# A change to a kernel

A Trainium2 kernel in Tile. Each change is traced through the code before it is run; then its result is given, and at the end why.

## The inputs

From the reference program:

~~~python
D_MODEL = 2048
BATCH = 1
SEQ = 256
DEPTH = 1
DEC_BATCH = 8
DEC_SEQ = 4
PAST_LEN = 2048
PAGE_SIZE = 128
HEAD_DIM = 64
N_RWKV_HEADS = D_MODEL // HEAD_DIM
D_RWKV = N_RWKV_HEADS * HEAD_DIM
D_DECAY_LORA = max(32, int(round(1.8 * D_MODEL ** 0.5 / 32)) * 32)
D_A_LORA = max(32, int(round(1.8 * D_MODEL ** 0.5 / 32)) * 32)
D_GATE_LORA = max(32, int(round(0.6 * D_MODEL ** 0.8 / 32)) * 32)
R_COLS = 3 * D_RWKV + D_DECAY_LORA + D_A_LORA + D_GATE_LORA
N_Q_HEADS = D_MODEL // HEAD_DIM
N_KV_HEADS = 8
GQA_GROUP = N_Q_HEADS // N_KV_HEADS
D_SWA = N_Q_HEADS * HEAD_DIM
D_KV = N_KV_HEADS * HEAD_DIM
WINDOW = 128
BLOCK = WINDOW
D_FF = 4 * D_MODEL
C_IN = R_COLS + D_SWA + 2 * D_KV + 2 * D_MODEL
RWKV_SPLITS = (D_RWKV, 2 * D_RWKV, 3 * D_RWKV, 3 * D_RWKV + D_DECAY_LORA, 3 * D_RWKV + D_DECAY_LORA + D_A_LORA)
IN_SPLITS = (R_COLS, R_COLS + D_SWA, R_COLS + D_SWA + D_KV, R_COLS + D_SWA + 2 * D_KV, R_COLS + D_SWA + 2 * D_KV + D_MODEL)
RMS_EPS = 1e-5
def setup_inputs(seed: int = 0) -> dict:
    key = jax.random.key(seed)
    ks = jax.random.split(key, 26)
    nrm = jax.random.normal
    f32 = jnp.float32
    L = DEPTH
    return {
        'x_prompt': nrm(ks[0], (BATCH, SEQ, D_MODEL), f32),
        'x_sample': nrm(ks[1], (DEC_BATCH, DEC_SEQ, D_MODEL), f32),
        'state_shift': nrm(ks[2], (L, DEC_BATCH, R_COLS), f32),
        'state_wkv': 0.5 * nrm(ks[3], (L, DEC_BATCH, N_RWKV_HEADS, HEAD_DIM, HEAD_DIM), f32),
        'cache_k_win': nrm(ks[4], (L, DEC_BATCH, WINDOW, N_KV_HEADS, HEAD_DIM), f32),
        'cache_v_win': nrm(ks[5], (L, DEC_BATCH, WINDOW, N_KV_HEADS, HEAD_DIM), f32),
        'norm_mix_w': 1.0 + 0.02 * nrm(ks[6], (L, D_MODEL), f32),
        'w_in': nrm(ks[7], (L, D_MODEL, C_IN), f32) * D_MODEL ** -0.5,
        'tshift_mu': jax.random.uniform(ks[8], (L, R_COLS), f32),
        'w0': jax.random.uniform(ks[9], (L, D_RWKV), f32, -6.0, 0.0),
        'w_lora': 0.5 * nrm(ks[10], (L, D_DECAY_LORA, D_RWKV), f32) * D_DECAY_LORA ** -0.5,
        'a0': 0.1 * nrm(ks[11], (L, D_RWKV), f32),
        'a_lora': 0.5 * nrm(ks[12], (L, D_A_LORA, D_RWKV), f32) * D_A_LORA ** -0.5,
        'g_lora': nrm(ks[13], (L, D_GATE_LORA, D_RWKV), f32) * D_GATE_LORA ** -0.5,
        'k_k': 0.85 + 0.05 * nrm(ks[14], (L, D_RWKV), f32),
        'k_a': 1.0 + 0.05 * nrm(ks[15], (L, D_RWKV), f32),
        'r_k': 0.1 * nrm(ks[16], (L, N_RWKV_HEADS, HEAD_DIM), f32),
        'ln_x_w': 1.0 + 0.02 * nrm(ks[17], (L, D_RWKV), f32),
        'ln_x_b': 0.02 * nrm(ks[18], (L, D_RWKV), f32),
        'attn_sinks': nrm(ks[19], (L, N_Q_HEADS), f32),
        'w_out': nrm(ks[20], (L, D_MODEL, D_MODEL), f32) * D_MODEL ** -0.5,
        'norm_mlp_w': 1.0 + 0.02 * nrm(ks[21], (L, D_MODEL), f32),
        'w_up': nrm(ks[22], (L, D_MODEL, D_FF), f32) * D_MODEL ** -0.5,
        'w_down': nrm(ks[23], (L, D_FF, D_MODEL), f32) * D_FF ** -0.5,
        'norm_final_w': 1.0 + 0.02 * nrm(ks[24], (D_MODEL,), f32),
    }
def setup_inputs(seed=0):
    import zlib
    import numpy as np
    out = dict(_drawn_inputs(seed))
    spreads = {}
    factors = {'ln_x_w': 8.0,
     'ln_x_b': 21.437,
     'norm_mlp_w': 3.145,
     'norm_final_w': 7.963,
     'attn_sinks': 4.55}
    for name, (base, spread) in spreads.items():
        noise = np.random.default_rng([zlib.crc32(name.encode()), seed]).standard_normal(out[name].shape)
        drawn = base * np.exp(spread * noise) if base else spread * noise
        out[name] = jnp.asarray(drawn.astype(out[name].dtype))
    for name, factor in factors.items():
        out[name] = (out[name] * factor).astype(out[name].dtype)
    return out
~~~

## The kernel

This version passes the check below. Parts that the changes do not touch are left out, as marked.

~~~python
from contextlib import ExitStack
from types import SimpleNamespace
import numpy as np
import concourse.bass as bass
import concourse.tile as tile
from concourse import mybir
F32 = mybir.dt.float32
F32R = mybir.dt.float32r
AF = mybir.ActivationFunctionType
ALU = mybir.AluOpType
AX = mybir.AxisListType
PSUM = bass.MemoryType.PSUM
DRAM = bass.MemoryType.DRAM
D = 2048
KT = D // 128
NS, NP = 32, 256
NT = NS + NP
NB, TS = 8, 4
NCH, C = 4, 64
GP = 2
NG = KT // GP
FF = 8192
RC = 6592
W = 128
RMS_EPS = 1e-5
GN_EPS = 64e-5
NU = 18 * GP
C1 = -0.5 * float(np.exp(-0.5))
BIG = 1e30
SIDE_STEPS = 3
QW = (64, 128, 192, 192)
QK = (0, 0, 0, 64)
QO = (0, 64, 192, 384)
LATE = 12
ATT_PACE = [(0, 1, 0, 0, 0, 0, 0)] + [(0, 1, 0, 1, 0, 1, 0)] * 11 + [(0,) * 7] * 4
HEADS = [(2 * (ct // 4) + h) * 4 + ct % 4 for ct in range(KT) for h in range(2)]
CPERM = np.concatenate([np.arange(h * 64, h * 64 + 64) for h in HEADS])
def _col_tiles():
    cols, idx = [], {}
    def add(name, c):
        idx[name] = len(cols)
        cols.append(c)
# ... lines 43 to 58 left out
COLS, TIX = _col_tiles()
MU_TILES = [f"r{c}" for c in range(KT)] + [f"k{c}" for c in range(KT)] + [f"v{c}" for c in range(KT)] + ["dw", "da", "dg0", "dg1"]
MU_IX = {n: i for i, n in enumerate(MU_TILES)}
VEC = ["w0", "a0", "k_k", "k_a", "r_k", "ln_x_w", "ln_x_b", "norm_mix_w", "norm_mlp_w", "norm_final_w"]
# ... lines 63 to 72 left out
    out["smask"] = np.concatenate([same & (sp < tp), same & (sp <= tp)], 1)
    out["sel"] = (p % 64)[:, None] == 32 + tp
    out["bmask"] = (sp // 4 == np.arange(8)[None, :])
    m = np.ones(300)
    m[0:40:5] = 0
    m[40::65] = 0
    out["scmask"] = np.broadcast_to(m, (128, 300))
    q = (p % 64)[:, None]
    d = np.concatenate([q + 64 * min(b, 2) - np.arange(QW[b])[None, :] for b in range(4)], 1).astype(np.float64)
    out["pdist"] = np.where((d >= 0) & (d <= 128), d, BIG)
    head = (2 * (np.arange(KT) // 4)[None, :] + (p // 64)[:, None]) * 4 + (np.arange(KT) % 4)[None, :]
    out["nslope"] = -(2.0 ** (-8.0 * (head + 1.0) / 32))
    sb = np.zeros((4, 128, 2, 160))
    for kvp in range(4):
        for r in range(128):
            b4, kv2, g, t = r // 32, (r // 16) % 2, (r // 4) % 4, r % 4
            slope = 2.0 ** (-8.0 * ((2 * kvp + kv2) * 4 + g + 1.0) / 32)
            for hb in range(2):
                b = hb * 4 + b4
                dist = 128 + t - np.arange(128)
                sb[kvp, r, hb, :128] = np.where((dist >= 0) & (dist <= 128), -slope * dist, -BIG)
                for b2 in range(8):
                    for t2 in range(4):
                        ok = b2 == b and t2 <= t
                        sb[kvp, r, hb, 128 + b2 * 4 + t2] = -slope * (t - t2) if ok else -BIG
    ip = np.zeros((128, 11, 32))
    for q in range(3):
        for r in range(11):
            if 3 * r + q < 32:
                ip[q * NU:(q + 1) * NU, r, 3 * r + q] = 1
    out["ipat"] = ip.reshape(128, 352)
    mats, off, o = [], {}, 0
    for k, a in out.items():
        off[k] = (o, a.shape[1])
        o += a.shape[1]
        mats.append(np.asarray(a, np.float32))
    return np.concatenate(mats, 1), off, sb.astype(np.float32).reshape(4, 128, 320)
CONST, COFF, SBIAS = _consts()
class Builder:
    def __init__(self, ctx, tc, io):
        self.ctx, self.tc, self.nc, self.io = ctx, tc, tc.nc, io
    def pool(self, name, bufs=1, space=None, ctx=None, side="left"):
        kw = {"reuse_waits": "tile", "side": side} if space is None else {"space": space}
        return (ctx or self.ctx).enter_context(self.tc.tile_pool(name=name, bufs=bufs, **kw))
    def load(self, dst, src):
        self.tc.keep_in_program_order(self.nc.sync.dma_start(out=dst, in_=src))
    def split(self, dst_hi, dst_lo, src, scale=None):
        nc = self.nc
        if scale is None:
            nc.scalar.copy(out=dst_hi, in_=src)
            nc.vector.tensor_tensor(out=dst_lo, in0=src, in1=dst_hi, op=ALU.subtract)
        else:
            nc.scalar.activation(out=dst_hi, in_=src, func=AF.Copy, scale=scale)
            nc.vector.scalar_tensor_tensor(out=dst_lo, in0=src, scalar=scale, in1=dst_hi, op0=ALU.mult, op1=ALU.subtract)
    def weights(self, src):
        nc = self.nc
        self.nw += 1
        wraw, whi, wlo = (p[self.nw % len(p)] for p in (self.wraw, self.whi, self.wlo))
        raw = wraw.tile([128, 1024], F32, name="raw")
        nc.sync.dma_start(out=raw, in_=src)
        hi = whi.tile([128, 1024], F32R, name="whi")
        lo = wlo.tile([128, 1024], F32R, name="wlo")
        self.split(hi, lo, raw)
        return hi, lo
    def dense(self, src, x, kts=range(KT), pre=None, m=128):
        nc = self.nc
        ps = self.ps_mm.tile([128, 512], F32, name="mm")
        if m < 128:
            nc.vector.memset(ps[m:128, :NT], 0.0)
        for i in range(0, len(kts), 8):
            whi, wlo = pre[i // 8] if pre else self.weights(src[i // 8])
            for k in range(8):
                a = whi[:, k * 128:k * 128 + m]
                hi, lo = x(kts[i + k])
                nc.tensor.matmul(ps[:m, :NT], lhsT=a, rhs=hi, start=(i + k == 0), stop=False)
                nc.tensor.matmul(ps[:m, :NT], lhsT=a, rhs=lo, start=False, stop=False)
            for k in range(8):
                nc.tensor.matmul(ps[:m, :NT], lhsT=wlo[:, k * 128:k * 128 + m], rhs=x(kts[i + k])[0],
                                 start=False, stop=(i + k == len(kts) - 1))
        return ps[:, :NT]
    def xin(self, kt):
        return self.xhi[:, kt, :], self.xlo[:, kt, :]
    def lora(self, parts, out=None):
        nc = self.nc
        ps = self.ps_lo.tile([128, 512], F32, name="lo")
        n = len(parts)
        for i, (a, b, hi, lo) in enumerate(parts):
            nc.tensor.matmul(ps[:, :NT], lhsT=a, rhs=hi, start=(i == 0), stop=False)
            nc.tensor.matmul(ps[:, :NT], lhsT=a, rhs=lo, start=False, stop=False)
            nc.tensor.matmul(ps[:, :NT], lhsT=b, rhs=hi, start=False, stop=(i == n - 1))
        return ps[:, :NT]
    def colsum(self, x, lhsT):
        ps = self.ps_lo.tile([128, 512], F32, name="lo")
        self.nc.tensor.matmul(ps[:, :NT], lhsT=lhsT, rhs=x, start=True, stop=True)
        return ps[:, :NT]
    def rstd(self, ps, tmp, out):
        nc = self.nc
        nc.vector.tensor_scalar(out=tmp, in0=ps, scalar1=1.0 / D, scalar2=RMS_EPS, op0=ALU.mult, op1=ALU.add)
        nc.scalar.activation(out=tmp, in_=tmp, func=AF.Sqrt)
        nc.vector.reciprocal(out=out, in_=tmp)
    def build(self):
        nc, io = self.nc, self.io
        self.const = self.pool("const")
        self.nw = 0
        self.wraw = [self.pool("wraw", 4)]
        self.whi = [self.pool("whi", 2)]
        self.wlo = [self.pool("wlo", 2)]
        self.act = self.pool("act")
        self.ps_mm = self.pool("ps_mm", 2, PSUM)
        self.ps_lo = self.pool("ps_lo", 1, PSUM)
        self.ps_gr = self.pool("ps_gr", 2, PSUM)
        self.ps_ch = self.pool("ps_ch", 2, PSUM)
        self.ps_y = self.pool("ps_y", 1, PSUM)
        self.dram = self.pool("scr", 1, DRAM)
        vec = self.const.tile([128, len(VEC), KT], F32, name="vec")
        nc.sync.dma_start(out=vec, in_=io["vec"])
        self.v = {n: vec[:, i, :] for i, n in enumerate(VEC)}
        self.ones = self.const.tile([128, 128], F32, name="ones")
        nc.gpsimd.memset(self.ones, 1.0)
        nc.scalar.activation(out=self.ones[:, 0:1], in_=self.ones[:, 0:1], func=AF.Square)
        self.cst = self.const.tile([128, CONST.shape[1]], F32, name="cst")
        self.c = {k: self.cst[:, o:o + n] for k, (o, n) in COFF.items()}
        self.xhi = self.act.tile([128, KT, NT], F32R, name="xhi")
        self.xlo = self.act.tile([128, KT, NT], F32R, name="xlo")
        self.mixd = self.dram.tile([KT, 128, NT], F32, name="mixd")
        self.ybd = self.dram.tile([KT, 128, NT], F32, name="ybd")
        with ExitStack() as p1, ExitStack() as ph:
            self.phase1(p1, ph)
        self.phase2()
    def phase1(self, c1, ph):
        nc, io = self.nc, self.io
        p1 = self.p1 = self.pool("p1", 1, ctx=c1)
        ewc, atc = ExitStack(), ExitStack()
        nmu = len(MU_TILES)
        v = self.v
        self.ew = self.pool("ew", 1, ctx=ewc, side="right")
        self.mu = self.ew.tile([128, nmu], F32, name="mu")
        self.omu = self.ew.tile([128, nmu], F32, name="omu")
        self.ss = self.ew.tile([128, nmu, 9], F32, name="ss")
        self.pe = [self.ew.tile([128, 297], F32, name=f"pe{i}") for i in range(2)]
        for t in self.pe:
            nc.gpsimd.memset(t[:, 0:1], 0.0)
        nc.sync.dma_start(out=self.mu, in_=io["mu"])
        self.lhi = p1.tile([128, 4, NT], F32R, name="lhi")
        self.llo = p1.tile([128, 4, NT], F32R, name="llo")
        self.at = self.pool("at", 1, ctx=atc, side="right")
        self.vt = self.at.tile([128, 5, 128], F32, name="vt")
        nc.gpsimd.memset(self.vt[:, 2:5, :], 0.0)
        with ExitStack() as st:
            xp = self.pool("xin", 1, ctx=st)
            x = xp.tile([128, KT, NT], F32, name="x")
            shi = xp.tile([128, KT, NT], F32R, name="shi")
            slo = xp.tile([128, KT, NT], F32R, name="slo")
            rstd = xp.tile([128, NT], F32, name="rstd")
            acc = xp.tile([128, 2, NT], F32, name="acc")
            pss = self.ps_lo.tile([128, 512], F32, name="lo")
            win4 = io["win"][TIX["dw"]:TIX["dw"] + 4].rearrange("t a p (k c) -> a p t k c", k=8)
            pz = [pool.tile([128, 512], F32, name=n)[:, :NT] for pool, n in ((self.ps_gr, "gr"), (self.ps_gr, "gr"), (self.ps_ch, "ch"), (self.ps_ch, "ch"))]
            def arrive(q):
                two = slice(2 * q, 2 * q + 2)
                for kt in (2 * q, 2 * q + 1):
                    w = v["norm_mix_w"][:, kt:kt + 1]
                    if kt % 2:
                        nc.vector.tensor_scalar(out=shi[:, kt, :], in0=x[:, kt, :], scalar1=w, scalar2=None, op0=ALU.mult)
                    else:
                        nc.scalar.activation(out=shi[:, kt, :], in_=x[:, kt, :], func=AF.Copy, scale=w)
                    nc.vector.scalar_tensor_tensor(out=slo[:, kt, :], in0=x[:, kt, :], scalar=w, in1=shi[:, kt, :], op0=ALU.mult, op1=ALU.subtract)
                sq = acc if q == 2 else xp.tile([128, 2, NT], F32, name="xsq", bufs=2)
# ... lines 241 to 246 left out
            def fetch(q):
                nc.sync.dma_start(out=x[:, 2 * q:2 * q + 2, :], in_=io["xT"][:, 2 * q:2 * q + 2, :])
            AHEAD = 2
            for q in range(AHEAD):
                fetch(q)
            for q in range(8):
                k2 = 2 * (q % 4)
                raw = self.wraw[0].tile([128, 4, 2, 128], F32, name="raw")
# ... lines 255 to 262 left out
                whi = self.whi[0].tile([128, 4, 2, 128], F32R, name="whi")
                wlo = self.wlo[0].tile([128, 4, 2, 128], F32R, name="wlo")
# ... lines 265 to 279 left out
            def rescale(kts):
                for kt in kts:
                    w = v["norm_mix_w"][:, kt:kt + 1]
                    if kt % 2:
                        nc.vector.scalar_tensor_tensor(out=x[:, kt, :], in0=x[:, kt, :], scalar=w, in1=pss[:, :NT], op0=ALU.mult, op1=ALU.mult)
                        self.split(self.xhi[:, kt, :], self.xlo[:, kt, :], x[:, kt, :])
                    else:
                        nc.gpsimd.tensor_tensor(out=x[:, kt, :], in0=x[:, kt, :], in1=rstd, op=ALU.mult)
                        self.split(self.xhi[:, kt, :], self.xlo[:, kt, :], x[:, kt, :], scale=w)
            def mid(i):
                z = self.shift(pz[i], ("dw", "da", "dg0", "dg1")[i], "ta", rstd)
                if i == 0:
                    nc.scalar.activation(out=z, in_=z, func=AF.Tanh)
                elif i > 1:
                    nc.scalar.activation(out=z, in_=z, func=AF.Tanh, scale=0.5)
                    nc.vector.tensor_scalar(out=z, in0=z, scalar1=0.5, scalar2=0.5, op0=ALU.mult, op1=ALU.add)
                self.split(self.lhi[:, i, :], self.llo[:, i, :], z)
            self.xcur, self.fac = lambda kt: (shi[:, kt, :], slo[:, kt, :]), rstd
            att = self.chained([self.attention(g) for g in range(4)])
            early = lambda n: self.dense(io["win"][TIX[n + "0"]], self.xcur)
            self.early = {}
            ps = early("k")
            mid(0)
            mid(1)
            rescale(range(2))
            self.early["k"] = self.shift(ps, "k0", "kx", rstd)
            ps = early("v")
            rescale(range(2, 6))
            self.early["v"] = self.shift(ps, "v0", "vx", rstd)
            ps = early("r")
            rescale(range(6, 10))
            self.early["r"] = self.shift(ps, "r0", "rx", rstd)
            next(att)
            rescale(range(10, 14))
            mid(2)
            next(att)
            rescale(range(14, KT))
            mid(3)
            self.xcur, self.fac = self.xin, None
        self.gp = self.pool("gp", 1, ctx=ph)
        self.fin = self.pool("fin", 1, ctx=ph)
        der = p1.tile([128, 4, KT], F32, name="der")
        self.hw0, self.ha0, self.hka, self.oka = (der[:, i, :] for i in range(4))
        nc.vector.tensor_scalar(out=self.hw0, in0=v["w0"], scalar1=0.5, scalar2=None, op0=ALU.mult)
        nc.vector.tensor_scalar(out=self.ha0, in0=v["a0"], scalar1=0.5, scalar2=None, op0=ALU.mult)
        nc.vector.tensor_scalar(out=self.hka, in0=v["k_a"], scalar1=0.5, scalar2=None, op0=ALU.mult)
        nc.vector.tensor_scalar(out=self.oka, in0=v["k_a"], scalar1=-0.5, scalar2=1.0, op0=ALU.mult, op1=ALU.add)
        self.sinks = p1.tile([128, KT], F32, name="sinks")
        nc.sync.dma_start(out=self.sinks, in_=io["sinks"])
        self.srow = p1.tile([128, 4], F32, name="srow")
        nc.sync.dma_start(out=self.srow, in_=io["srow"])
        self.qbd = self.at.tile([128, NB, 32], F32, name="qbd")
        nc.gpsimd.memset(self.qbd, 0.0)
        self.qz = [self.at.tile([128, 4, 2, 64], F32, name=f"qz{i}") for i in range(2)]
        for t in self.qz:
            nc.gpsimd.memset(t, 0.0)
        self.Ss = self.at.tile([128, 2, 256], F32, name="Ss")
        nc.gpsimd.memset(self.Ss[:, :, 160:256], 0.0)
        self.GR = [p1.tile([128, 2, NCH, C], F32, name=f"GR{i}") for i in range(4)]
        for t in self.GR:
            nc.gpsimd.memset(t[64:128, 0], 0.0)
            nc.gpsimd.memset(t[0:64, 1], 0.0)
        self.YS = [p1.tile([128, GP, 2, 64], F32, name=f"YS{i}") for i in range(2)]
        self.DiM = [p1.tile([128, 2, NS], F32, name=f"DiM{i}") for i in range(2)]
        self.EM = [p1.tile([128, 2, 40], F32, name=f"EM{i}") for i in range(2)]
        self.cbd = p1.tile([128, GP, 2, 64], F32, name="cbd")
        for t in self.YS + self.DiM + self.EM + [self.cbd]:
            nc.gpsimd.memset(t, 0.0)
        self.att_done = -1
        side = []
        G = None
        for ct in range(KT):
            if ct % GP == 0:
                G = self.group_begin(ct // GP)
            for i, _ in enumerate(self.pair(G, ct % GP)):
                self.advance(side, SIDE_STEPS)
                for _ in range(ATT_PACE[ct][i]):
                    next(att, None)
            if ct % GP == GP - 1:
                last = ct >= LATE
                side += [(self.chain(G), -1), (self.finish(G, last), 4 if last else ct // 4)]
            if 1 <= ct <= 4:
                flat = lambda t: t.rearrange("t b d -> (t b d)").rearrange("(a c) -> a c", a=16)
                self.load(flat(io["o_vws"][ct - 1]), flat(io["cv"][ct - 1, TS:W]))
        nc.sync.dma_start(out=io["o_shift"], in_=self.ss)
        self.tga = {}
        def gate(ct):
            ps = self.dense(io["win"][TIX[f"ga{ct}"]], self.xin)
            self.tga[ct] = self.fin.tile([128, NT], F32, name="tga", bufs=KT - LATE)
            nc.scalar.activation(out=self.tga[ct], in_=ps, func=AF.Tanh, scale=0.5)
            self.advance(side, SIDE_STEPS)
        late = iter(range(LATE, KT))
        for n, _ in enumerate(att):
            self.advance(side, SIDE_STEPS)
            if n >= 9 and n < 11:
                gate(next(late))
        atc.close()
        ewc.close()
        xm = self.pool("xm", 1, side="right")
        self.h = xm.tile([128, KT, NT], F32, name="h")
        self.mhi = xm.tile([128, 8, NT], F32R, name="mhi")
        self.mlo = xm.tile([128, 8, NT], F32R, name="mlo")
        for q in range(0, 8, 2):
            nc.sync.dma_start(out=self.h[:, q:q + 2, :], in_=self.mixd[q:q + 2].rearrange("c p t -> p c t"))
        for half, ct in enumerate(late):
            gate(ct)
            for i in range(half * 4, half * 4 + 4):
                self.split(self.mhi[:, i, :], self.mlo[:, i, :], self.h[:, i, :], scale=0.5)
        for q in range(8, KT, 2):
            nc.sync.dma_start(out=self.h[:, q:q + 2, :], in_=io["xT"][:, q:q + 2, :])
        self.att_done = 4
        for q in range(0, 8, 2):
            nc.sync.dma_start(out=self.h[:, q:q + 2, :], in_=io["xT"][:, q:q + 2, :])
        for ct in list(range(8, KT)) + list(range(8)):
            ps = self.dense(io["wout"][ct, 0:1], lambda kt: (self.mhi[:, kt, :], self.mlo[:, kt, :]), range(8))
            nc.vector.tensor_tensor(out=self.h[:, ct, :], in0=self.h[:, ct, :], in1=ps, op=ALU.add)
            self.advance(side, SIDE_STEPS)
        for ct in range(8, LATE):
            self.split_mixed(ct, self.xhi[:, ct, :], self.xlo[:, ct, :])
        while side:
            self.advance(side, 1)
    def split_mixed(self, ct, hi, lo, t=None):
        if t is None:
            t = self.fin.tile([128, NT], F32, name="ybr", bufs=1)
            self.nc.sync.dma_start(out=t, in_=self.mixd[ct])
        self.split(hi, lo, t, scale=0.5)
    @staticmethod
    def chained(gens):
        for g in gens:
            for _ in g:
                yield 0
    def advance(self, side, n):
        for _ in range(n):
            for i, (gen, need) in enumerate(side):
                if need > self.att_done:
                    continue
                if next(gen, 1) == 1:
                    side.pop(i)
                break
    def shift(self, ps, name, tag, rstd=None):
        nc = self.nc
        i = MU_IX[name]
        pe = self.pe[i % 2]
        pes = pe[:, 257:297].rearrange("p (b f) -> p b f", f=5)
        nc.scalar.copy(out=pes[:, :, 0], in_=self.ss[:, i, 1:9])
        b4 = lambda t: t[:, 0:NS].rearrange("p (b t) -> p b t", t=TS)
        o = self.ew.tile([128, NT], F32, name=tag)
        bt = self.ew.tile([128, NT], F32, name="bt")
        omu = self.omu[:, i:i + 1]
        if rstd is None:
            nc.scalar.copy(out=pes[:, :, 1:5], in_=b4(ps))
            nc.scalar.copy(out=pe[:, 1:257], in_=ps[:, NS:NT])
            nc.scalar.activation(out=bt, in_=ps, func=AF.Copy, scale=omu)
        else:
            nc.vector.tensor_tensor(out=pes[:, :, 1:5], in0=b4(ps), in1=b4(rstd), op=ALU.mult)
            nc.vector.tensor_tensor(out=pe[:, 1:257], in0=ps[:, NS:NT], in1=rstd[:, NS:NT], op=ALU.mult)
            nc.scalar.activation(out=b4(bt), in_=pes[:, :, 1:5], func=AF.Copy, scale=omu)
            nc.scalar.activation(out=bt[:, NS:NT], in_=pe[:, 1:257], func=AF.Copy, scale=omu)
        mu = self.mu[:, i:i + 1]
        nc.vector.scalar_tensor_tensor(out=b4(o), in0=pes[:, :, 0:4], scalar=mu, in1=b4(bt), op0=ALU.mult, op1=ALU.add)
        nc.vector.scalar_tensor_tensor(
            out=o[:, NS:NT], in0=pe[:, 0:256], scalar=mu, in1=bt[:, NS:NT], op0=ALU.mult, op1=ALU.add)
        nc.scalar.copy(out=self.ss[:, i, :], in_=pe[:, 256:297:5])
        return o
    def projected(self, c, ct):
        if ct == 0:
            return self.early[c]
        return self.shift(self.dense(self.io["win"][TIX[f"{c}{ct}"]], self.xin), f"{c}{ct}", f"{c}x")
    def lora_weights(self, src, tag, ew):
        nc = self.nc
        raw = self.fin.tile([128, 256], F32, name="lraw", bufs=1)
        nc.sync.dma_start(out=raw, in_=src)
        hi = ew.tile([128, 256], F32R, name=f"{tag}h", bufs=1)
        lo = ew.tile([128, 256], F32R, name=f"{tag}l", bufs=1)
        self.split(hi, lo, raw)
        return hi, lo
    def group_begin(self, g):
        gp = self.gp
        G = SimpleNamespace(g=g)
        G.Z = [gp.tile([128, 2, GP, 64], F32, name="Z", bufs=8) for _ in range(NCH)]
        G.DE = gp.tile([128, GP, 12], F32, name="DE", bufs=3)
        G.RH = gp.tile([128, GP, NCH], F32, name="RH", bufs=3)
        G.T, G.GB, G.GR, G.BKT, G.GS, G.Zs, G.bv, G.bkS = ([None] * GP for _ in range(8))
        G.R = gp.tile([128, GP, 64], F32, name="R", bufs=3)
        G.scr1 = self.dram.tile([NU, 32, 32], F32, name="scr1", bufs=2)
        G.scr2 = self.dram.tile([NU, 32, 32], F32, name="scr2", bufs=2)
        return G
    def pair(self, G, p):
        nc, io, ew, gp = self.nc, self.io, self.ew, self.gp
# ... lines 469 to 473 left out
        wa = lambda i: slice(i * 128, (i + 1) * 128)
        ps = self.lora([(lh[:, wa(0)], ll[:, wa(0)], self.lhi[:, 0, :], self.llo[:, 0, :])])
        tw = ew.tile([128, NT], F32, name="tw", tag="sq")
        nc.scalar.activation(out=tw, in_=ps, func=AF.Tanh, bias=self.hw0[:, col], scale=0.5)
        lw = ew.tile([128, 300], F32, name="lw")
# ... lines 479 to 483 left out
        nc.gpsimd.memset(lw[:, 40:300:65], 0.0)
        for sg, tk, lo in ((seg_s, ts_, TS), (seg_p, tp_, C)):
            nc.gpsimd.tensor_scalar(out=sg(lw)[:, :, 1:lo + 1], in0=tk(tw), scalar1=1.0, scalar2=C1, op0=ALU.add, op1=ALU.mult)
        E = ew.tile([128, 300], F32, name="E")
        nc.vector.tensor_tensor_scan(out=E, data0=self.c["scmask"], data1=lw, initial=0.0, op0=ALU.mult, op1=ALU.add)
        Di = ew.tile([128, NT], F32, name="Di")
# ... lines 490 to 498 left out
        nc.scalar.copy(out=G.DE[:, p, 8:12], in_=seg_p(E)[:, :, 64])
        ps = self.lora([(lh[:, wa(1)], ll[:, wa(1)], self.lhi[:, 1, :], self.llo[:, 1, :])])
        ta = ew.tile([128, NT], F32, name="ta")
        nc.scalar.activation(out=ta, in_=ps, func=AF.Tanh, bias=self.ha0[:, col], scale=0.5)
        kh = ew.tile([128, NT], F32, name="kh")
        nc.scalar.activation(out=kh, in_=ta, func=AF.Identity, bias=self.oka[:, col], scale=self.hka[:, col])
        nc.vector.tensor_tensor(out=kh, in0=kh, in1=kx, op=ALU.mult)
        sq = ew.tile([128, NT], F32, name="sq")
        nc.scalar.activation(out=sq, in_=kx, func=AF.Square, scale=v["k_k"][:, col])
        ps = self.ps_lo.tile([128, 512], F32, name="lo")
# ... lines 509 to 511 left out
        RH = G.RH[:, p, :]
        rhs_ = ew.tile([128, NS], F32, name="rhs")
# ... lines 514 to 520 left out
        mrho = ew.tile([128, NCH, C], F32, name="mrho", tag="lw")
# ... lines 522 to 529 left out
        bk = ew.tile([128, NCH, 2, C], F32, name="bk")
        abd, bbd = (ew.tile([128, 2, 2, NS], F32, name=n, bufs=2) for n in ("abd", "bbd"))
        T = G.T[p] = gp.tile([128, 2, NCH, 128], F32, name="T", bufs=4)
# ... lines 533 to 546 left out
        tr = self.ps_gr.tile([128, 512], F32, name="gr")
# ... lines 548 to 556 left out
        Zs = G.Zs[p] = gp.tile([128, 64], F32, name="Zs", bufs=4)
# ... lines 558 to 561 left out
        bkS = G.bkS[p] = gp.tile([128, 128], F32, name="bkS", bufs=4)
        nc.scalar.copy(out=bkS, in_=tr[:, 384:512])
        BKT = G.BKT[p] = gp.tile([128, NCH, 128], F32, name="BKT", bufs=4)
        tr = self.ps_gr.tile([128, NCH, 128], F32, name="gr")
# ... lines 566 to 574 left out
        GB = G.GB[p] = gp.tile([128, NCH, 64], F32, name="GB", bufs=4)
        GR = G.GR[p] = self.GR[ct % 4]
        grs = [self.ps_gr.tile([128, NCH, 128], F32, name="gr") for h in range(2)]
# ... lines 578 to 590 left out
        GS = G.GS[p] = gp.tile([128, 2, 2, NS], F32, name="GS", bufs=4)
        gr = self.ps_gr.tile([128, 512], F32, name="gr")
# ... lines 593 to 599 left out
        S0 = gp.tile([128, NB, 64], F32, name="S0", bufs=1)
        nc.sync.dma_start(out=S0, in_=io["wkv"][ct])
        rt = self.ps_gr.tile([128, NB, 64], F32, name="gr")
        nc.tensor.matmul(rt, lhsT=flat(abd), rhs=S0, start=True, stop=True)
        rm = gp.tile([128, NB, 64], F32, name="rm", tag="t25")
# ... lines 605 to 607 left out
        ps = self.colsum(sq, self.c["bones"])
        bv = G.bv[p] = gp.tile([128, NT], F32, name="bv", bufs=4)
        nc.vector.tensor_tensor(out=bv, in0=ps, in1=vx, op=ALU.mult)
        yield 0
    def chain(self, G):
        nc, io, gp = self.nc, self.io, self.gp
        g = G.g
        ident = self.c["ident"]
        Z = G.Z
# ... lines 617 to 619 left out
        bank = lambda: self.ps_ch.tile([128, 512], F32, name="ch")
        bank64 = lambda: bank()[:, 0:GP * 64].rearrange("p (a b) -> p a b", b=64)
        U = gp.tile([3 * NU, 32, 32], F32, name="U")
        A = gp.tile([3 * NU, 11, 32], F32, name="A")
# ... lines 624 to 629 left out
        for j in range(1, 31):
            n, m = -(-j // 3), 31 - j
            tmp = gp.tile([3 * NU, 96], F32, name="utmp", bufs=1)
# ... lines 633 to 642 left out
        YT = gp.tile([128, GP, NCH, 64], F32, name="YT", bufs=2)
        YS = self.YS[g % 2]
        Y1 = gp.tile([128, GP * NCH, 32], F32, name="Y1", tag="t1", bufs=2)
        X1 = gp.tile([128, GP * NCH, 32], F32, name="X1", tag="t1", bufs=2)
# ... lines 647 to 659 left out
        zs = gp.tile([128, GP, 64], F32, name="zs")
# ... lines 661 to 670 left out
        Pm = gp.tile([128, GP, NCH, 32], F32, name="Pm", tag="t1", bufs=2)
# ... lines 672 to 693 left out
        ys = gp.tile([128, GP, 64], F32, name="ys", tag="zs")
        nc.vector.tensor_tensor(out=ys, in0=yp, in1=G.R, op=ALU.add)
        NR = 5 * GP
        cen = gp.tile([128, NR, 64], F32, name="cen")
        st = gp.tile([128, 3, NR], F32, name="gst", bufs=2)
        mean, var, rs = (st[:, i, :] for i in range(3))
        def center(y, rows):
            m = mean[:, rows]
            nc.vector.tensor_reduce(out=m, in_=y, axis=AX.X, op=ALU.add)
            nc.vector.tensor_scalar(out=m, in0=m, scalar1=1.0 / 64, scalar2=None, op0=ALU.mult)
            n = rows.stop - rows.start
            nc.vector.tensor_tensor(out=cen[:, rows], in0=y, in1=m.unsqueeze(2).broadcast_to([128, n, 64]), op=ALU.subtract)
        center(ys, slice(4 * GP, NR))
        yield 0
        Sm = gp.tile([128, GP, 64], F32, name="Sm", bufs=2)
# ... lines 709 to 711 left out
        y = self.ps_y.tile([128, NCH, 2, 64], F32, name="y")
        for c in range(NCH):
# ... lines 714 to 717 left out
                    nc.tensor.matmul(za[hs[h], p, :], lhsT=G.T[p][:, h, c, 0:64], rhs=Zc[:, h, p, :], start=True, stop=True)
            zs = gp.tile([128, GP, 64], F32, name="zs")
            nc.scalar.copy(out=zs, in_=za)
            yield 0
            sa = bank64()
            for h in range(2):
                for p in range(GP):
                    nc.tensor.matmul(y[hs[p], c, h, :], lhsT=G.T[p][:, h, c, 64:128], rhs=Zc[:, h, p, :], start=(c == 0 and h == 0), stop=False)
            for p in range(GP):
                for h in range(2):
                    nc.tensor.matmul(sa[hs[h], p, :], lhsT=YT[hs[h], p, c, :], rhs=zs[hs[h], p, :], start=True, stop=True)
            yield 0
            for h in range(2):
                nc.vector.tensor_tensor(out=Zc[hs[h], h], in0=sa[hs[h]], in1=G.RH[hs[h], :, c:c + 1].broadcast_to([64, GP, 64]), op=ALU.mult)
            sn = bank64()
            for p in range(GP):
                for h in range(2):
                    nc.tensor.matmul(sn[hs[h], p, :], lhsT=G.BKT[p][:, c, hs[h]], rhs=Zc[:, h, p, :], start=True, stop=True)
            for h in range(2):
                for p in range(GP):
                    nc.tensor.matmul(y[hs[p], c, h, :], lhsT=G.GR[p][:, h, c, :], rhs=Zc[:, h, p, :], start=False, stop=(c == NCH - 1 and h == 1))
            yield 0
            Sn = gp.tile([128, GP, 64], F32, name="Sm", bufs=2)
            nc.vector.tensor_tensor(out=Sn, in0=sn, in1=Sm, op=ALU.add)
            nc.vector.tensor_tensor(out=Sn, in0=Sn, in1=G.DE[:, :, 8 + c:9 + c].broadcast_to([128, GP, 64]), op=ALU.mult)
            Sm = Sn
            if c + 1 < NCH:
                for h in range(2):
                    nc.scalar.copy(out=Z[c + 1][hs[h], h], in_=Sm[hs[h]])
            else:
                nc.sync.dma_start(out=io["o_wkvp"][g], in_=Sm)
            yield 0
        center(y.rearrange("q c h i -> q (c h) i"), slice(0, 4 * GP))
        gsq = gp.tile([128, NR, 64], F32, name="gsq", tag="t25")
        nc.scalar.activation(out=gsq, in_=cen, func=AF.Square)
        yield 0
        nc.vector.tensor_reduce(out=var, in_=gsq, axis=AX.X, op=ALU.add)
        nc.vector.tensor_scalar(out=var, in0=var, scalar1=1.0 / 64, scalar2=GN_EPS, op0=ALU.mult, op1=ALU.add)
        nc.scalar.activation(out=rs, in_=var, func=AF.Sqrt)
        nc.vector.reciprocal(out=rs, in_=rs)
        n4 = 4 * GP
        nc.gpsimd.tensor_tensor(out=cen[:, 0:n4], in0=cen[:, 0:n4], in1=rs[:, 0:n4].unsqueeze(2).broadcast_to([128, n4, 64]), op=ALU.mult)
        for h in range(2):
            nc.gpsimd.tensor_tensor(out=self.cbd[hs[h], :, h, :], in0=cen[hs[h], n4:NR], in1=rs[hs[h], n4:NR].unsqueeze(2).broadcast_to([64, GP, 64]), op=ALU.mult)
        yield 0
        G.yc = [gp.tile([128, NT], F32, name="yc", bufs=3) for _ in range(GP)]
        tr = bank().rearrange("q (c p t) -> q c p t", c=NCH, p=GP)
        for c in range(NCH):
            nc.tensor.transpose(tr[:, c].rearrange("q p t -> q (p t)"), cen[:, 2 * c:2 * c + 2, :].rearrange("q h i -> q (h i)"), ident)
        tn = bank()[:, 0:GP * NS].rearrange("q (p t) -> q p t", p=GP)
        for p in range(GP):
            nc.tensor.matmul(tn[:, p, :], lhsT=self.cbd[:, p].rearrange("q h i -> q (h i)"), rhs=self.c["sel"], start=True, stop=True)
        for p in range(GP):
            w, bias = (self.v[n][:, g * GP + p:g * GP + p + 1] for n in ("ln_x_w", "ln_x_b"))
            nc.scalar.activation(out=G.yc[p][:, NS:NT].rearrange("q (c t) -> q c t", c=NCH), in_=tr[:, :, p, :], func=AF.Identity, bias=bias, scale=w)
            nc.scalar.activation(out=G.yc[p][:, 0:NS], in_=tn[:, p, :], func=AF.Identity, bias=bias, scale=w)
        yield 0
        for p in range(GP):
            S0 = gp.tile([128, NB, 64], F32, name="S0", bufs=1)
            nc.sync.dma_start(out=S0, in_=io["wkv"][g * GP + p])
            zm = gp.tile([128, NB, 64], F32, name="zm", tag="t25")
            nc.gpsimd.tensor_tensor(out=zm, in0=G.Zs[p].unsqueeze(1).broadcast_to([128, NB, 64]),
                                    in1=self.c["bmask"].unsqueeze(2).broadcast_to([128, NB, 64]), op=ALU.mult)
            sn = bank().rearrange("p (a b) -> p a b", b=64)
            nc.tensor.matmul(sn, lhsT=G.bkS[p], rhs=zm, start=True, stop=True)
            nc.vector.tensor_tensor(out=S0, in0=sn, in1=S0, op=ALU.add)
            nc.gpsimd.tensor_tensor(out=S0, in0=S0, in1=G.DE[:, p, 0:8].unsqueeze(2).broadcast_to([128, NB, 64]), op=ALU.mult)
            nc.sync.dma_start(out=io["o_wkvs"][g * GP + p], in_=S0)
            yield 0
    def finish(self, G, last):
        nc, io, fin = self.nc, self.io, self.fin
        for p in range(GP):
            ct = G.g * GP + p
            hi, lo = self.lora_weights(io["lora2"][ct], "lg", fin)
            if last:
                ta = self.tga[ct]
            else:
                ps = self.dense(io["win"][TIX[f"ga{ct}"]], self.xin)
                ta = fin.tile([128, NT], F32, name="tga", bufs=KT - LATE)
                nc.scalar.activation(out=ta, in_=ps, func=AF.Tanh, scale=0.5)
            yield 0
            w = lambda i: slice(i * 128, (i + 1) * 128)
            gl = self.lora([(hi[:, w(i)], lo[:, w(i)], self.lhi[:, 2 + i, :], self.llo[:, 2 + i, :]) for i in range(2)])
            yc = G.yc[p]
            nc.gpsimd.tensor_tensor(out=yc, in0=yc, in1=G.bv[p], op=ALU.add)
            nc.vector.tensor_tensor(out=yc, in0=yc, in1=gl, op=ALU.mult)
            nc.vector.scalar_tensor_tensor(out=yc, in0=ta, scalar=1.0, in1=yc, op0=ALU.add, op1=ALU.mult)
            yb = fin.tile([128, NT], F32, name="ybr")
            nc.sync.dma_start(out=yb, in_=self.ybd[ct])
            nc.gpsimd.tensor_tensor(out=yc, in0=yc, in1=yb, op=ALU.add)
            if last:
                self.split_mixed(ct, self.xhi[:, ct, :], self.xlo[:, ct, :], yc)
            else:
                nc.sync.dma_start(out=self.mixd[ct], in_=yc)
            yield 0
    def attention(self, g):
        nc, io, at = self.nc, self.io, self.at
        ident = self.c["ident"]
        win = io["win"]
        def taken(out, ps):
            if self.fac is None:
                nc.scalar.copy(out=out, in_=ps)
            else:
                nc.vector.tensor_tensor(out=out, in0=ps, in1=self.fac, op=ALU.mult)
        ps = self.dense(win[TIX[f"ak{g}"]], self.xcur)
        ks = at.tile([128, NT], F32, name="ks")
        taken(ks, ps)
        nc.sync.dma_start(out=io["o_kwp"][g], in_=ks[:, NT - W:NT])
        sb = at.tile([128, 2, 160], F32, name="sb")
        nc.sync.dma_start(out=sb.rearrange("p a b -> p (a b)"), in_=io["sbias"][g])
        yield 0
        ps = self.dense(win[TIX[f"av{g}"]], self.xcur)
        vs = at.tile([128, NT], F32, name="vs", tag="tg", bufs=1)
        taken(vs, ps)
        tr = self.ps_gr.tile([128, 512], F32, name="gr")
        for c in range(2):
            nc.tensor.transpose(tr[:, c * 128:c * 128 + 128], vs[:, NS + c * 128:NS + c * 128 + 128], ident)
        nc.tensor.transpose(tr[:, 256:384], vs[:, 0:128], ident)
        vt = self.vt
        nc.scalar.copy(out=vt[:, 0:2, :].rearrange("p a b -> p (a b)"), in_=tr[:, 0:256])
        for i, c, r in ((2, 0, slice(0, 64)), (3, 1, slice(0, 64)), (4, 0, slice(64, 128))):
            nc.gpsimd.tensor_copy(out=vt[r, i, :], in_=vt[r, c, :])
        vn = at.tile([128, 128], F32, name="vn")
        nc.scalar.copy(out=vn, in_=tr[:, 256:384])
        nc.sync.dma_start(out=io["o_vwp"][g], in_=vt[:, 1, :])
        nc.sync.dma_start(out=io["o_vwn"][g], in_=vn[0:NS])
        yield 0
        qbd = self.qbd
        tgs = at.tile([128, 4, NS], F32, name="tgs")
        hs = [slice(0, 64), slice(64, 128)]
        for j in range(4):
            ct = g * 4 + j
            col = slice(ct, ct + 1)
            ps = self.dense(win[TIX[f"gb{ct}"]], self.xin)
            tg = at.tile([128, NT], F32, name="tg", bufs=1)
            nc.scalar.activation(out=tg, in_=ps, func=AF.Tanh, scale=0.5)
            nc.gpsimd.tensor_copy(out=tgs[:, j, :], in_=tg[:, 0:NS])
            yield 0
            ps = self.dense(win[TIX[f"q{ct}"]], self.xin)
            qz = self.qz[ct % 2]
            for h in range(2):
                nc.scalar.activation(out=qz[hs[h], :, h, :], in_=ps[hs[h], NS:NT].rearrange("p (b t) -> p b t", t=64), func=AF.Copy, scale=0.125)
            for h in range(2):
                o = h * 16 + j * 4
                nc.scalar.activation(out=qbd[hs[h], :, o:o + 4], in_=ps[hs[h], 0:NS].rearrange("p (b t) -> p b t", t=TS), func=AF.Copy, scale=0.125)
            S = at.tile([128, 576], F32, name="S", bufs=1)
            m = at.tile([128, 4, 4], F32, name="am", bufs=2)
            mx, nm, den, es = (m[:, i, :] for i in range(4))
            sps = [self.ps_gr.tile([128, 512], F32, name="gr") for _ in range(2)]
            seg = lambda b: slice(QO[b], QO[b] + QW[b])
            for b in range(4):
                o = QO[b] - (QO[2] if b >= 2 else 0)
                nc.tensor.matmul(sps[b // 2][:, o:o + QW[b]], lhsT=qz[:, b].rearrange("p h t -> p (h t)"),
                                 rhs=ks[:, NS + QK[b]:NS + QK[b] + QW[b]], start=True, stop=True)
            for i, (o, n) in enumerate(((0, QO[2]), (QO[2], 576 - QO[2]))):
                nc.vector.scalar_tensor_tensor(out=S[:, o:o + n], in0=self.c["pdist"][:, o:o + n], scalar=self.c["nslope"][:, col],
                                               in1=sps[i][:, 0:n], op0=ALU.mult, op1=ALU.add)
            for b in range(2):
                nc.vector.tensor_reduce(out=mx[:, b:b + 1], in_=S[:, seg(b)], axis=AX.X, op=ALU.max)
            nc.vector.tensor_reduce(out=mx[:, 2:4], in_=S[:, QO[2]:576].rearrange("p (b k) -> p b k", b=2), axis=AX.X, op=ALU.max)
            nc.vector.tensor_scalar(out=mx, in0=mx, scalar1=self.sinks[:, col], scalar2=None, op0=ALU.max)
            nc.vector.tensor_scalar(out=nm, in0=mx, scalar1=-1.0, scalar2=None, op0=ALU.mult)
            for b in range(4):
                nc.scalar.activation(out=S[:, seg(b)], in_=S[:, seg(b)], func=AF.Exp, bias=nm[:, b:b + 1], accum_out=den[:, b:b + 1])
            nc.scalar.activation(out=es, in_=mx, func=AF.Exp, scale=-1.0, bias=self.sinks[:, col])
# ... lines 883 to 886 left out
            pts = [self.ps_gr.tile([128, 512], F32, name="gr") for _ in range(2)]
            pS = at.tile([128, 5, 128], F32, name="pS", bufs=1)
# ... lines 889 to 892 left out
            av = self.ps_lo.tile([128, 4, 2, 64], F32, name="lo")
# ... lines 894 to 897 left out
            yb = at.tile([128, NP], F32, name="yb", bufs=1)
# ... lines 899 to 903 left out
        sp = self.ps_gr.tile([128, 2, 256], F32, name="gr")
        for b in range(NB):
            if b % 4 == 0:
                kc = at.tile([128, 4, W + TS], F32, name="kc")
# ... lines 908 to 914 left out
        S = self.Ss[:, :, 0:160]
        nc.vector.tensor_tensor(out=S, in0=sp[:, :, 0:160], in1=sb, op=ALU.add)
        m = at.tile([128, 4, 2], F32, name="sm")
# ... lines 918 to 929 left out
        pt = self.ps_gr.tile([128, 512], F32, name="gr")
# ... lines 931 to 933 left out
        pP = at.tile([128, 256], F32, name="pP", tag="pS")
        pN = at.tile([128, 256], F32, name="pN", tag="yb")
        nc.scalar.copy(out=pP, in_=pt[:, 0:256])
        nc.scalar.copy(out=pN, in_=pt[:, 256:512])
        av = self.ps_lo.tile([128, 512], F32, name="lo")
        nc.tensor.matmul(av[:, 0:256], lhsT=vn, rhs=pN, start=True, stop=False)
        for b in range(NB):
            if b % 4 == 0:
                vp = at.tile([128, 4, 128], F32, name="vp", tag="kc")
# ... lines 943 to 945 left out
        ysb = at.tile([128, 4, NS], F32, name="ysb")
# ... lines 947 to 957 left out
    def phase2(self):
        nc, io, h = self.nc, self.io, self.h
        p2 = self.pool("p2", 1)
        self.wraw = self.wraw * 4 + [self.pool("wraw2", 1)]
        self.whi = self.whi * 2 + [self.pool("whi2", 1)]
        self.wlo = self.wlo * 2 + [self.pool("wlo2", 1)]
        acc = p2.tile([128, NT], F32, name="acc")
        rstd = p2.tile([128, NT], F32, name="rstd")
        def square_sum(ct):
            s = p2.tile([128, NT], F32, name="sq", bufs=2)
            if ct == 0:
                nc.scalar.activation(out=acc, in_=h[:, ct, :], func=AF.Square)
            else:
                nc.scalar.activation(out=s, in_=h[:, ct, :], func=AF.Square)
                nc.vector.tensor_tensor(out=acc, in0=acc, in1=s, op=ALU.add)
        hx = lambda kt: (self.xhi[:, kt, :], self.xlo[:, kt, :]) if kt < 8 else (self.mhi[:, kt - 8, :], self.mlo[:, kt - 8, :])
        for ct in range(KT):
            ps = self.dense(io["wout"][ct, 1:2], self.xin, range(8, KT))
            nc.vector.tensor_tensor(out=h[:, ct, :], in0=h[:, ct, :], in1=ps, op=ALU.add)
            t = p2.tile([128, NT], F32, name="hw", bufs=2)
# ... lines 978 to 982 left out
        for fb in range(FF // D):
            uh = p2.tile([128, KT, NT], F32R, name="uh", bufs=2)
            ul = p2.tile([128, KT, NT], F32R, name="ul", bufs=2)
            for f in range(KT):
                ps = self.dense(io["wup"][fb * KT + f], hx)
                r = p2.tile([128, NT], F32, name="ur", bufs=3)
# ... lines 989 to 998 left out
        ps = self.ps_gr.tile([128, 512], F32, name="gr")
# ... lines 1000 to 1002 left out
        tok = p2.tile([128, 4], F32, name="tok")
# ... lines 1004 to 1008 left out
        dg = p2.tile([128, 3, 128], F32, name="dg")
# ... lines 1010 to 1014 left out
        fac = self.ps_ch.tile([128, 512], F32, name="ch")
# ... lines 1016 to 1025 left out
def _tiles(w):
    n = w.shape[1] // 128
    return np.ascontiguousarray(w.reshape(2, 8, 128, n, 128).transpose(3, 0, 2, 1, 4).reshape(n, 2, 128, 1024))
def _pad(a, n):
    return np.concatenate([a, np.zeros(a.shape[:-1] + (n - a.shape[-1],), a.dtype)], -1)
# ... lines 1031 to 1067 left out
OUTS = {
# ... lines 1069 to 1098 left out
def program(tc, io):
    with ExitStack() as ctx:
        Builder(ctx, tc, io).build()
def kernel(**inputs):
    import concourse.bacc as _bacc
    from concourse.bass_utils import run_bass_kernel_spmd as _run
    arrays = _layout(inputs)
    nc = _bacc.Bacc("TRN2", target_bir_lowering=False, num_devices=1, dynamic_dma_scratch_size=1024)
    io = {k: nc.dram_tensor(k, a.shape, F32, kind="ExternalInput").ap() for k, a in arrays.items()}
    for k, s in OUTS.items():
        io[k] = nc.dram_tensor(k, s, F32, kind="ExternalOutput").ap()
    with tile.TileContext(nc, schedule_with_timeline_sim=True) as tc:
        program(tc, io)
    res = _run(nc, [arrays], core_ids=[0]).results[0]
    return _unlayout({k: np.asarray(res[k]) for k in OUTS})
~~~

## The check

Each version is built for the chip and then run in the instruction-level simulator with its race detector on. The run must end, and the outputs must be finite and agree with the reference within bounds. A version can fail by a data race, a semaphore race, a deadlock, NaN or inf, wrong values, a read of memory that it has not written, or a refusal by the build. The simulator fills memory that was never written with NaN and refuses most reads of bytes that still belong to an earlier tile. Tile gives a tile its slot at its first write; tiles of one tag take their slots in the order in which the code first writes them, while other ready work may be reordered; a deadlock over slots is found when the kernel is built.

## Change 1, to the kernel above

~~~diff
--- before.py
+++ after.py
@@ -152,9 +152,9 @@
         return ps[:, :NT]
     def xin(self, kt):
         return self.xhi[:, kt, :], self.xlo[:, kt, :]
-    def lora(self, parts, out=None):
+    def lora(self, parts, pool=None, name="lo"):
         nc = self.nc
-        ps = self.ps_lo.tile([128, 512], F32, name="lo")
+        ps = (pool or self.ps_lo).tile([128, 512], F32, name=name)
         n = len(parts)
         for i, (a, b, hi, lo) in enumerate(parts):
             nc.tensor.matmul(ps[:, :NT], lhsT=a, rhs=hi, start=(i == 0), stop=False)
@@ -797,7 +797,7 @@
                 nc.scalar.activation(out=ta, in_=ps, func=AF.Tanh, scale=0.5)
             yield 0
             w = lambda i: slice(i * 128, (i + 1) * 128)
-            gl = self.lora([(hi[:, w(i)], lo[:, w(i)], self.lhi[:, 2 + i, :], self.llo[:, 2 + i, :]) for i in range(2)])
+            gl = self.lora([(hi[:, w(i)], lo[:, w(i)], self.lhi[:, 2 + i, :], self.llo[:, 2 + i, :]) for i in range(2)], self.ps_ch, "ch")
             yc = G.yc[p]
             nc.gpsimd.tensor_tensor(out=yc, in0=yc, in1=G.bv[p], op=ALU.add)
             nc.vector.tensor_tensor(out=yc, in0=yc, in1=gl, op=ALU.mult)
~~~

### Trace

1. Hunk 1: `lora` swaps its unused `out=None` for `pool=None, name="lo"`, and its PSUM tile comes from `(pool or self.ps_lo)`. Hunk 2: in `finish`, the gate lora passes `self.ps_ch, "ch"`, so `gl` moves from `ps_lo` (one buffer, tag "lo") to `ps_ch` (two buffers, tag "ch"). Shapes, matmul flags and readers are unchanged.

2. Are the calls well formed? `pair` calls `self.lora([...])` with one argument and keeps "lo". `pool or self.ps_lo` with a pool object yields the pool, unless that object tests false, which nothing printed suggests. The tile is `[128, 512]` F32, 2048 bytes, one bank, the same as `bank()`'s tile of name "ch". PSUM has 8 banks: 2+1+2+2+1 = 8, unchanged.

3. Is accumulation still right? The first matmul has `start=(i == 0)`, the last `stop=(i == n - 1)`, n = 2. The Trainium skill's PSUM page says a first matmul with the flag clears the bank's bits over the quadrants written; here M is 128, so all four. No other tile shares the bank while `gl` lives. The reader is `nc.vector.tensor_tensor(out=yc, in0=yc, in1=gl, op=ALU.mult)`, VectorE with one PSUM input, legal. Values are unaffected.

4. Who else holds "ch"? `chain` takes each of its `bank()` tiles there. `sa` and `sn` cross a yield, one at a time in the printed loop. If `finish` of an earlier group runs at that yield, `gl` takes the other slot, and its release needs `yc`, `bv`, the lora weights and `self.lhi` and `self.llo`, all from earlier code. Closed for one live bank.

5. Where are both slots live at once? In the normalisation step: `tr = bank()...`, then `tn = bank()...`, then for each p both are read by the activations that write `G.yc[p]`. Neither slot is free until `G.yc[1]` has been written.

6. What does the write of `G.yc[1]` wait for? `G.yc = [gp.tile([128, NT], F32, name="yc", bufs=3) for _ in range(GP)]`: three slots, two tiles per group. The second tile of a group needs the first tile of the previous group released if both groups are outstanding. That release comes from the previous group's `finish`, after its multiply by `gl`.

7. Can two groups be outstanding before the first is finished? `side += [(self.chain(G), -1), (self.finish(G, last), 4 if last else ct // 4)]`. Groups 6 and 7 end at ct 13 and 15, both `last`, need 4. `self.att_done = 4` comes only after the attention tail, the gates and the reloads. Until then `advance` skips `finish(6)` by `if need > self.att_done: continue` and goes on to `chain(7)`, which has need -1.

8. Does `chain(7)` reach its `yc` step by then? Seven pace entries per pair suggest up to 7 yields, so 21 advances per pair; ct 14 and 15 give about 42 to whatever remains of earlier work and `chain(6)`. The tail `for n, _ in enumerate(att)` reaches at least n = 10, as the gates at n 9 and 10 are meant to be used: 11 trips give 33 advances. Four gates in all give 12 more, so about 45. The printed part of `chain` needs 1 + 16 + 1 + 1 = 19 yields before the `yc` step; yields in the elimination part are left out, as are some of those of `attention`. With 30-odd in total per chain, the step is reached. The exact count cannot be formed.

9. Follow that case before the change. `chain(7)` writes `yc[0]` in the third slot, and `yc[1]` waits for `finish(6)`, p = 0. That `finish` used a "lo" bank, free of this chain, so the scheduler could run it ahead and release the slot.

10. After the change: `chain(7)` holds both "ch" slots with `tr` and `tn`. `yc[1]` waits for group 6's `yc[0]`. That waits for the multiply by `gl`. `gl` needs a "ch" slot, and is in addition ordered after `chain(7)`'s two `sn` banks, written earlier in code under the same tag; those need `tr` or `tn` released. `tr` and `tn` wait for `yc[1]`. The cycle is closed, and reordering other work cannot open it.

11. Do earlier groups meet it? They have need 0 to 2 and become eligible as attention groups end; at the front of `side` they usually run before the next chain's `yc` step. In that order `gl` precedes `tr`, with no cycle. The late pair is the exposed one.

12. Ranking: no race or wrong value was found, as Tile orders the moved tile. The one fault is the slot cycle of "ch" against "yc" between `chain(7)` and `finish(6)`, found at build if the left-out yield counts let `chain(7)` get there before `att_done = 4`, which the pacing makes likely. The forecast is a deadlock.

Verdict before the run: it deadlocks (chance of passing: 24 in 100).

### Result

The version deadlocked.

~~~text
DeadlockException: Deadlock detected!
Tile lraw_14181 (needed by I-14182, InstDMACopy from kernel.py::451) is waiting for a slot of tag 'lraw' (without tag= or offset=, a tile's tag is its name) of pool 'fin' (bufs=1); all of that tag's slots are held by lraw_14128.
Tile lgh_14130 (needed by I-14132, InstTensorCopy from kernel.py::122) is waiting for a slot of tag 'lgh' (without tag= or offset=, a tile's tag is its name) of pool 'fin' (bufs=1); all of that tag's slots are held by lgh_14109.
Tile S0_14050 (needed by I-14051, InstDMACopy from kernel.py::777) is waiting for a slot of tag 'S0' (without tag= or offset=, a tile's tag is its name) of pool 'gp' (bufs=1); all of that tag's slots are held by S0_14041.
Tile zm_14052 (needed by I-14053, InstTensorTensor from kernel.py::779) is waiting for a slot of tag 't25' of pool 'gp' (bufs=1); all of that tag's slots are held by zm_14043.
Tile ybr_14176 (needed by I-14177, InstDMACopy from kernel.py::806) is waiting for a slot of tag 'ybr' (without tag= or offset=, a tile's tag is its name) of pool 'fin' (bufs=1); all of that tag's slots are held by ybr_14123.
Tile yc_13957 (needed by I-13968, InstActivation from kernel.py::772) is waiting for a slot of tag 'yc' (without tag= or offset=, a tile's tag is its name) of pool 'gp' (bufs=3); all of that tag's slots are held by yc_12626, yc_12627, yc_13956.
Tile ch_14045 (needed by I-14046, InstMatmult from kernel.py::782) is waiting for a slot of tag 'ch' (without tag= or offset=, a tile's tag is its name) of pool 'ps_ch' (bufs=2); all of that tag's slots are held by ch_13958, ch_13963.
Tile whi_14823 (needed by I-14825, InstTensorCopy from kernel.py::122) is waiting for a slot of tag 'whi' (without tag= or offset=, a tile's tag is its name) of pool 'whi' (bufs=2); all of that tag's slots are held by whi_14707, whi_14745.
[cut]
~~~

## Trying a fix

Step 10 found this cycle: yc_13957 is chain(7)'s yc[1]; yc_12626 and yc_12627 are group 6's. The holders ch_13958 and ch_13963 are tr and tn, and ch_14045 is the second `sn`, queued ahead of finish(6)'s `gl`. The message is cut.

~~~diff
--- before.py
+++ after.py
@@ -761,4 +761,6 @@
             nc.gpsimd.tensor_tensor(out=self.cbd[hs[h], :, h, :], in0=cen[hs[h], n4:NR], in1=rs[hs[h], n4:NR].unsqueeze(2).broadcast_to([64, GP, 64]), op=ALU.mult)
         yield 0
+        while g == NG - 1 and self.att_done < 4:
+            yield 0
         G.yc = [gp.tile([128, NT], F32, name="yc", bufs=3) for _ in range(GP)]
         tr = bank().rearrange("q (c p t) -> q c p t", c=NCH, p=GP)
~~~

Once `att_done` is 4, `advance` exhausts finish(6), which stands before chain(7) in `side`. Its `gl` banks and last `yc` reads therefore precede chain(7)'s `tr` and `tn` in code. No pair follows chain(7), so its pause starves no later group, and no SBUF or PSUM is added. `while side` drains the remainder. The remaining risk is another slot cycle in left-out lines or one exposed by the later chain tail, which weighs little. Chance of passing: 88 in 100.

The patched version passed the check.

The run confirms that with chain(7) paused until `att_done` is 4 the build finds no slot cycle and the outputs agree; it was not run on a chip. The patch cures the fault and keeps both hunks, but gives up emitting chain(7)'s tail earlier. `bufs=4` for "yc" is another place, untried; its space is unknown.

The cause calls ch_14045 "the second `sn`". It is the first, for p = 0: it lies between S0_14041 and the next trip's S0_14050.

## Why change 1 failed

The deciding rule is given by the check: tiles of one tag are first written in code order, while other ready work may be reordered. Before the change `gl` took "lo", which `chain` does not hold in its printed lines. So `finish(6)`, though later in the code, could be moved ahead of the waiting write of `G.yc[1]` and release its slot.

On a chip. The build stops while the instructions are being ordered, so no program exists and nothing reaches a chip.

The trace in hindsight. The forecast was right, and step 10 decided it.

One slip: step 7 says `att_done = 4` comes after "the reloads"; the last reload from `io["xT"]`, for q in 0 to 6, follows it. The conclusion stands.

Recounted: 1 + 16 + 1 + 1 = 19 printed yields, and at least 33 + 12 = 45 advances. Step 8 leaned on left-out yields in `chain` and `attention`; the result settles that doubt, as the state loop's tiles come before `finish`'s `lgh_14109`. The 14 ids from `lgh_14109` to `ybr_14123` leave no room for a 48-matmul `dense`, so `finish` ran its `last` branch. The patched version passed with only `chain(7)` held back, which bears out step 11's choice of the late pair; its "usually" for earlier groups rests on left-out lines.

To carry over. When a tile moves to another pool's tag, list that tag's first writes in code order, and check that the moved tile and each earlier one can get a slot without waiting, directly or through other tiles, for a slot that comes free only after the moved tile's reader. An earlier tile held that way does no harm while the tag still has a slot for the others.
